# Folding the output transpose and store into the last down-projection of the FFN

A Trainium2 kernel in raw Bass, reviewed for correctness before it was run.

## The reference

~~~python
import math
import jax, jax.numpy as jnp
from jax import lax
import numpy as np
D_MODEL = 1024
BATCH = 1
SEQ = 1024
DEPTH = 1
DEC_BATCH = 8
DEC_SEQ = 1
PAST_LEN = 2048
PAGE_SIZE = 128
HEAD_DIM = 64
HEADS_PER_GROUP = 8
WINDOWS = (128, 512, 2048)
DILATIONS = (1, 4, 16)
N_GROUPS = 3
ATTN_WIDTH = N_GROUPS * HEADS_PER_GROUP * HEAD_DIM
ATTN_OUT = HEADS_PER_GROUP * HEAD_DIM
ROT_DIM = HEAD_DIM // 4
ROPE_THETA = 500000.0
MLSTM_HEADS = 8
MLSTM_DQK = 64
MLSTM_DV = 128
MLSTM_QK_WIDTH = MLSTM_HEADS * MLSTM_DQK
MLSTM_V_WIDTH = MLSTM_HEADS * MLSTM_DV
MLSTM_CHUNK = 64
D_FF = -(-8 * D_MODEL // (3 * 256)) * 256
NORM_EPS = 1e-6
SPLITS = (ATTN_WIDTH, ATTN_WIDTH, ATTN_WIDTH, MLSTM_QK_WIDTH, MLSTM_QK_WIDTH,
          MLSTM_V_WIDTH, MLSTM_V_WIDTH, 2 * MLSTM_HEADS, D_MODEL, D_MODEL)
D_IN = sum(SPLITS)
kernel_name = "hybrid_dilated_swa_mlstm_step"
def _rmsnorm(x, g):
    xf = x.astype(jnp.float32)
    y = xf * lax.rsqrt(jnp.mean(xf * xf, axis=-1, keepdims=True) + NORM_EPS)
    return (y * g.astype(jnp.float32)).astype(x.dtype)
def _rope_partial(x, pos):
    half = ROT_DIM // 2
    inv_freq = jnp.exp(-math.log(ROPE_THETA) * jnp.arange(0, ROT_DIM, 2, dtype=jnp.float32) / ROT_DIM)
    ang = pos[:, None] * inv_freq[None, :]
    cos = jnp.cos(ang)[None, :, None, :]
    sin = jnp.sin(ang)[None, :, None, :]
    xf = x.astype(jnp.float32)
    x1, x2, rest = xf[..., :half], xf[..., half:ROT_DIM], xf[..., ROT_DIM:]
    out = jnp.concatenate([x1 * cos - x2 * sin, x2 * cos + x1 * sin, rest], axis=-1)
    return out.astype(x.dtype)
def _project(x, pos, norm1_g, w_in, b_if, q_norm_g, k_norm_g):
    B, T, _ = x.shape
    h = _rmsnorm(x, norm1_g)
    z = jnp.einsum('btd,de->bte', h, w_in)
    offs = np.cumsum(SPLITS)[:-1].tolist()
    qa, ka, va, qm, km, vm, om, gif, ga, gb = jnp.split(z, offs, axis=-1)
    nh = N_GROUPS * HEADS_PER_GROUP
    qa = _rope_partial(_rmsnorm(qa.reshape(B, T, nh, HEAD_DIM), q_norm_g), pos)
    ka = _rope_partial(_rmsnorm(ka.reshape(B, T, nh, HEAD_DIM), k_norm_g), pos)
    va = va.reshape(B, T, nh, HEAD_DIM)
    grp = lambda a: a.reshape(B, T, N_GROUPS, HEADS_PER_GROUP, HEAD_DIM)
    qm = qm.reshape(B, T, MLSTM_HEADS, MLSTM_DQK) * (MLSTM_DQK ** -0.5)
    km = km.reshape(B, T, MLSTM_HEADS, MLSTM_DQK)
    vm = vm.reshape(B, T, MLSTM_HEADS, MLSTM_DV)
    gif = gif.astype(jnp.float32) + b_if.astype(jnp.float32)
    ig = gif[..., :MLSTM_HEADS]
    lf = jax.nn.log_sigmoid(gif[..., MLSTM_HEADS:])
    return grp(qa), grp(ka), grp(va), qm, km, vm, om, ig, lf, ga, gb
def _to_residues(a, d):
    B, S = a.shape[:2]
    rest = a.shape[2:]
    return a.reshape(B, S // d, d, *rest).swapaxes(1, 2).reshape(B * d, S // d, *rest)
def _from_residues(a, d, B):
    N, L = a.shape[:2]
    rest = a.shape[2:]
    return a.reshape(B, d, L, *rest).swapaxes(1, 2).reshape(B, L * d, *rest)
def _banded_causal_attention(q, k, v, span):
    N, L, H, Dh = q.shape
    blk = span
    nb = -(-L // blk)
    pad = nb * blk - L
    padf = lambda a: jnp.pad(a.astype(jnp.float32), ((0, 0), (0, pad), (0, 0), (0, 0))).reshape(N, nb, blk, H, Dh)
    qb, kb, vb = padf(q), padf(k), padf(v)
    def with_prev(a):
        prev = jnp.pad(a[:, :-1], ((0, 0), (1, 0), (0, 0), (0, 0), (0, 0)))
        return jnp.concatenate([prev, a], axis=2)
    kk, vv = with_prev(kb), with_prev(vb)
    s = jnp.einsum('nbqhd,nbkhd->nbhqk', qb, kk) * (Dh ** -0.5)
    qi = jnp.arange(blk)[:, None]
    ki = jnp.arange(2 * blk)[None, :]
    dist = qi + blk - ki
    band = (dist >= 0) & (dist <= span)
    not_before_start = (ki >= blk)[None] | (jnp.arange(nb)[:, None, None] > 0)
    mask = band[None] & not_before_start
    s = jnp.where(mask[None, :, None], s, -jnp.inf)
    lse = jax.nn.logsumexp(s, axis=-1)
    p = jnp.exp(s - lse[..., None])
    o = jnp.einsum('nbhqk,nbkhd->nbqhd', p, vv).reshape(N, nb * blk, H, Dh)[:, :L]
    lse = lse.transpose(0, 1, 3, 2).reshape(N, nb * blk, H)[:, :L]
    return o, lse
def _combine_groups(outs, lses):
    w = jax.nn.softmax(jnp.stack(lses, axis=0), axis=0)
    return jnp.einsum('gbth,gbthd->bthd', w, jnp.stack(outs, axis=0))
def _prompt_attention(qa, ka, va):
    B, S = qa.shape[:2]
    outs, lses, kvs = [], [], []
    for g in range(N_GROUPS):
        d = DILATIONS[g]
        span = WINDOWS[g] // d
        o, lse = _banded_causal_attention(_to_residues(qa[:, :, g], d), _to_residues(ka[:, :, g], d),
                                          _to_residues(va[:, :, g], d), span)
        outs.append(_from_residues(o, d, B))
        lses.append(_from_residues(lse, d, B))
        keep = min(WINDOWS[g], S)
        kvs.append(jnp.stack([ka[:, S - keep:, g], va[:, S - keep:, g]], axis=2))
    return _combine_groups(outs, lses), kvs
def _sample_attention(qa, ka, va, caches):
    T = qa.shape[1]
    outs, lses, kvs = [], [], []
    for g in range(N_GROUPS):
        d = DILATIONS[g]
        span = WINDOWS[g] // d
        cache = caches[g]
        wb = cache.shape[1]
        kvc = jnp.concatenate([cache, jnp.stack([ka[:, :, g], va[:, :, g]], axis=2).astype(cache.dtype)], axis=1)
        idx = wb + jnp.arange(T)[:, None] - jnp.arange(span + 1)[None, :] * d
        valid = idx >= 0
        kvg = jnp.take(kvc, jnp.clip(idx, 0, None), axis=1).astype(jnp.float32)
        s = jnp.einsum('bthd,btjhd->bthj', qa[:, :, g].astype(jnp.float32), kvg[:, :, :, 0]) * (HEAD_DIM ** -0.5)
        s = jnp.where(valid[None, :, None, :], s, -jnp.inf)
        lse = jax.nn.logsumexp(s, axis=-1)
        p = jnp.exp(s - lse[..., None])
        outs.append(jnp.einsum('bthj,btjhd->bthd', p, kvg[:, :, :, 1]))
        lses.append(lse)
        kvs.append(kvc[:, kvc.shape[1] - wb:])
    return _combine_groups(outs, lses), kvs
def _mlstm_chunk(carry, inputs):
    C, n, m = (c.astype(jnp.float32) for c in carry)
    q, k, v, ig, lf = inputs
    q, k, v = q.astype(jnp.float32), k.astype(jnp.float32), v.astype(jnp.float32)
    L = q.shape[1]
    b = jnp.cumsum(lf, axis=1)
    tri = jnp.tril(jnp.ones((L, L), dtype=bool))
    D = b[:, :, None, :] - b[:, None, :, :] + ig[:, None, :, :]
    D = jnp.where(tri[None, :, :, None], D, -jnp.inf)
    inter = b + m[:, None, :]
    m_t = jnp.maximum(inter, jnp.max(D, axis=2))
    w = jnp.exp(D - m_t[:, :, None, :])
    wqk = w * jnp.einsum('bthd,bshd->btsh', q, k)
    dec = jnp.exp(inter - m_t)
    num = dec[..., None] * jnp.einsum('bthd,bhde->bthe', q, C) + jnp.einsum('btsh,bshe->bthe', wqk, v)
    den = dec * jnp.einsum('bthd,bhd->bth', q, n) + jnp.sum(wqk, axis=2)
    h = num / jnp.maximum(jnp.abs(den), jnp.exp(-m_t))[..., None]
    m_new = m_t[:, -1]
    dstate = jnp.exp(b[:, -1] + m - m_new)
    ws = jnp.exp(b[:, -1:, :] - b + ig - m_new[:, None, :])
    C_new = dstate[..., None, None] * C + jnp.einsum('bsh,bshd,bshe->bhde', ws, k, v)
    n_new = dstate[..., None] * n + jnp.einsum('bsh,bshd->bhd', ws, k)
    return (C_new, n_new, m_new), h
def _mlstm_prompt(q, k, v, ig, lf):
    B, S = q.shape[:2]
    nc = S // MLSTM_CHUNK
    ch = lambda a: a.reshape(B, nc, MLSTM_CHUNK, *a.shape[2:]).swapaxes(0, 1)
    init = (jnp.zeros((B, MLSTM_HEADS, MLSTM_DQK, MLSTM_DV), jnp.float32),
            jnp.zeros((B, MLSTM_HEADS, MLSTM_DQK), jnp.float32),
            jnp.zeros((B, MLSTM_HEADS), jnp.float32))
    state, hs = lax.scan(_mlstm_chunk, init, (ch(q), ch(k), ch(v), ch(ig), ch(lf)))
    return state, hs.swapaxes(0, 1).reshape(B, S, MLSTM_HEADS, MLSTM_DV)
def _merge_and_ffn(x, o_att, h_m, om, ga, gb, w_att_out, w_m_out, w_o, norm2_g, w_gate, w_up, w_down):
    B, T, _ = x.shape
    ya = jnp.einsum('bte,ed->btd', o_att.reshape(B, T, ATTN_OUT).astype(x.dtype), w_att_out)
    hm = jax.nn.sigmoid(om) * h_m.reshape(B, T, MLSTM_V_WIDTH).astype(x.dtype)
    yb = jnp.einsum('bte,ed->btd', hm, w_m_out)
    mixed = jax.nn.sigmoid(ga) * ya + jax.nn.sigmoid(gb) * yb
    x = x + jnp.einsum('btd,de->bte', mixed, w_o)
    h = _rmsnorm(x, norm2_g)
    ff = jax.nn.silu(jnp.einsum('btd,df->btf', h, w_gate)) * jnp.einsum('btd,df->btf', h, w_up)
    return x + jnp.einsum('btf,fd->btd', ff, w_down)
def setup_inputs(seed: int = 0) -> dict:
    key = jax.random.key(seed)
    ks = jax.random.split(key, 24)
    f = jnp.float32
    nrm = jax.random.normal
    return {
        "x_prompt": nrm(ks[0], (BATCH, SEQ, D_MODEL), f),
        "x_sample": nrm(ks[1], (DEC_BATCH, DEC_SEQ, D_MODEL), f),
        "cache_kv_w128": nrm(ks[2], (DEC_BATCH, min(WINDOWS[0], PAST_LEN), 2, HEADS_PER_GROUP, HEAD_DIM), f),
        "cache_kv_w512": nrm(ks[3], (DEC_BATCH, min(WINDOWS[1], PAST_LEN), 2, HEADS_PER_GROUP, HEAD_DIM), f),
        "cache_kv_w2048": nrm(ks[4], (DEC_BATCH, min(WINDOWS[2], PAST_LEN), 2, HEADS_PER_GROUP, HEAD_DIM), f),
        "state_mlstm_C": 0.5 * nrm(ks[5], (DEC_BATCH, MLSTM_HEADS, MLSTM_DQK, MLSTM_DV), f),
        "state_mlstm_n": 0.5 * nrm(ks[6], (DEC_BATCH, MLSTM_HEADS, MLSTM_DQK), f),
        "state_mlstm_m": nrm(ks[7], (DEC_BATCH, MLSTM_HEADS), f),
        "norm1_g": 1.0 + 0.1 * nrm(ks[8], (D_MODEL,), f),
        "w_in": nrm(ks[9], (D_MODEL, D_IN), f) * D_MODEL ** -0.5,
        "b_if": jnp.concatenate([0.1 * nrm(ks[10], (MLSTM_HEADS,), f),
                                 3.0 + 0.1 * nrm(ks[11], (MLSTM_HEADS,), f)]),
        "q_norm_g": 1.0 + 0.1 * nrm(ks[12], (HEAD_DIM,), f),
        "k_norm_g": 1.0 + 0.1 * nrm(ks[13], (HEAD_DIM,), f),
        "w_att_out": nrm(ks[14], (ATTN_OUT, D_MODEL), f) * ATTN_OUT ** -0.5,
        "w_m_out": nrm(ks[15], (MLSTM_V_WIDTH, D_MODEL), f) * MLSTM_V_WIDTH ** -0.5,
        "w_o": nrm(ks[16], (D_MODEL, D_MODEL), f) * D_MODEL ** -0.5,
        "norm2_g": 1.0 + 0.1 * nrm(ks[17], (D_MODEL,), f),
        "w_gate": nrm(ks[18], (D_MODEL, D_FF), f) * D_MODEL ** -0.5,
        "w_up": nrm(ks[19], (D_MODEL, D_FF), f) * D_MODEL ** -0.5,
        "w_down": nrm(ks[20], (D_FF, D_MODEL), f) * D_FF ** -0.5,
    }
def reference(x_prompt, x_sample, cache_kv_w128, cache_kv_w512, cache_kv_w2048,
              state_mlstm_C, state_mlstm_n, state_mlstm_m,
              norm1_g, w_in, b_if, q_norm_g, k_norm_g, w_att_out, w_m_out, w_o,
              norm2_g, w_gate, w_up, w_down):
    S = x_prompt.shape[1]
    T = x_sample.shape[1]
    pos_p = jnp.arange(S, dtype=jnp.float32)
    qa, ka, va, qm, km, vm, om, ig, lf, ga, gb = _project(x_prompt, pos_p, norm1_g, w_in, b_if, q_norm_g, k_norm_g)
    o_att_p, kv_p = _prompt_attention(qa, ka, va)
    (C_p, n_p, m_p), h_p = _mlstm_prompt(qm, km, vm, ig, lf)
    y_prompt = _merge_and_ffn(x_prompt, o_att_p, h_p, om, ga, gb, w_att_out, w_m_out, w_o,
                              norm2_g, w_gate, w_up, w_down)
    pos_s = jnp.arange(T, dtype=jnp.float32) + PAST_LEN
    qa_s, ka_s, va_s, qm_s, km_s, vm_s, om_s, ig_s, lf_s, ga_s, gb_s = _project(
        x_sample, pos_s, norm1_g, w_in, b_if, q_norm_g, k_norm_g)
    o_att_s, kv_s = _sample_attention(qa_s, ka_s, va_s, (cache_kv_w128, cache_kv_w512, cache_kv_w2048))
    (C_s, n_s, m_s), h_s = _mlstm_chunk((state_mlstm_C, state_mlstm_n, state_mlstm_m),
                                        (qm_s, km_s, vm_s, ig_s, lf_s))
    y_sample = _merge_and_ffn(x_sample, o_att_s, h_s, om_s, ga_s, gb_s, w_att_out, w_m_out, w_o,
                              norm2_g, w_gate, w_up, w_down)
    return (y_prompt, y_sample, kv_p[0], kv_p[1], kv_p[2], C_p, n_p, m_p,
            kv_s[0], kv_s[1], kv_s[2], C_s, n_s, m_s)
_drawn_inputs = setup_inputs
def setup_inputs(seed=0):
    import zlib
    import numpy as np
    out = dict(_drawn_inputs(seed))
    spreads = {}
    factors = {'q_norm_g': 8.0}
    for name, (base, spread) in spreads.items():
        noise = np.random.default_rng([zlib.crc32(name.encode()), seed]).standard_normal(out[name].shape)
        drawn = base * np.exp(spread * noise) if base else spread * noise
        out[name] = __import__('jax').numpy.asarray(drawn.astype(out[name].dtype))
    for name, factor in factors.items():
        out[name] = (out[name] * factor).astype(out[name].dtype)
    return out
~~~

## The kernel before

This version passed the check below.

Parts that the change does not touch are left out, as marked.

~~~python
import math
from contextlib import ExitStack
import concourse.bass as bass
from concourse import mybir
F32 = mybir.dt.float32
F32R = mybir.dt.float32r
ALU = mybir.AluOpType
ACT = mybir.ActivationFunctionType
AX = mybir.AxisListType
P = 128
D = 1024
S = 1024
NB = 8
T = S + NB
SEG = T // 3
KD = D // P
NT = S // P
H = 8
DH = 64
DV = 128
G = 3
WINDOWS = (128, 512, 2048)
DILS = (1, 4, 16)
AW = G * H * DH
DFF = 2816
EPS = 1e-6
NEG = -1e30
SCALE = DH ** -0.5
CQM, CKM, CVM, COM = 3 * AW, 3 * AW + 512, 3 * AW + 1024, 3 * AW + 2048
CIF = COM + 1024
CGA, CGB = CIF + 16, CIF + 16 + 1024
CW = 512
RAW = 3
RING = 15
PAST = 2048
def bc(ap, shape):
    return ap.unsqueeze(len(shape) - 1).to_broadcast(shape)
STEPS = tuple(min(d, S // P) for d in DILS)
# ... lines 39 to 93 left out
    return out
class Core:
    def __init__(self, nc, t, o, top):
        self.nc, self.t, self.o, self.top = nc, t, o, top
        self.phase = None
        self.stale, self.cleared = [], []
        self.pending, self.open = [], []
        sb, sem, dram = self.sb, self.sem, self.dram
        self.ps = top.enter_context(nc.psum_tensor("ps", [P, 8, 512], F32))
        self.pieces = weight_pieces(t)
        self.raw = sb("raw", [P, RAW, CW])
        self.whi = sb("whi", [P, RING, CW], F32R)
        self.wlo = sb("wlo", [P, RING, CW], F32R)
        self.raw_in = [sem(f"raw_in{i}") for i in range(RAW)]
        self.w_hi, self.w_lo, self.w_used = sem("w_hi"), sem("w_lo"), sem("w_used")
        self.landed, at = [], [0] * RAW
        for p, parts in enumerate(self.pieces):
            at[p % RAW] += 16 * len(parts)
            self.landed.append(at[p % RAW])
        self.loaded = self.split = self.taken = 0
        self.copies = cache_copies(t, o)
        self.copied = 0
        self.cache_out = sem("cache_out")
        names = [f"b_zout{i}" for i in range(4)]
        names += ["g_mout", "c_out", "s_rows", "r_out", *(f"y_out{i}" for i in range(4)), "o_gin"]
        self.stores = {name: sem(name) for name in names}
        self.ident = sb("ident", [P, P])
        self.ones = sb("ones", [P, P])
        self.x_t = dram("x_t", (KD, P, T))
        self.z_raw = dram("z_raw", (G, 2, NB, 512))
        self.z_s = dram("z_s", (G, 3, NB, 512))
        self.m_tok = dram("m_tok", (NT, P, 3, 512))
        self.m_tr = dram("m_tr", (2, NT, P, 512))
        self.zm_s = dram("zm_s", (NB, 2048))
        self.neg_all = dram("neg_all", (NT, H, P))
        self.if_s = dram("if_s", (2, H, NB))
        self.om_s = dram("om_s", (KD, P, NB))
        self.a_tr = dram("a_tr", (G, 2, NT, P, 512))
        self.a_v = dram("a_v", (G, NT, P, 512))
        self.o_grp = dram("o_grp", (G, NT, P, 512))
        self.ml_nat = dram("ml_nat", (G, 2, S, H))
        self.cf_nat = dram("cf_nat", (G, S, 8))
        self.h_mem = dram("h_mem", (KD, P, T))
        self.gates = dram("gates", (2 * KD, P, T))
        self.att_t = dram("att_t", (4, P, T))
        self.hm_t = dram("hm_t", (KD, P, T))
        self.dve = Chain(nc.vector, sem("dve_c"))
        self.act = Chain(nc.scalar, sem("act_c"))
        self.pool = Chain(nc.gpsimd, sem("pool_c"))
# ... lines 143 to 154 left out
    def sem(self, name):
        handle = self.nc.alloc_semaphore(name=name)
        if self.phase is not None:
            self.phase.append(handle)
        return handle
    def store_sem(self, name):
        return self.stores[name]
    def end_phase(self):
        for handle in self.cleared:
            self.nc.release_semaphore(handle)
# ... lines 165 to 178 left out
    def sb(self, name, shape, dt=F32, ctx=None):
        return (ctx or self.top).enter_context(self.nc.sbuf_tensor(name, shape, dt))
    def dram(self, name, shape):
        return self.nc.dram_tensor(name, shape, F32, kind="Internal").ap()
    def load_weights(self, until):
        sp = self.nc.sync
        for p in range(self.loaded, min(until + RAW, len(self.pieces))):
            if p >= RAW:
                sp.wait_ge(self.w_lo, p - RAW + 1)
            for src, c in self.pieces[p]:
                sp.dma_start(self.raw[:, p % RAW, c:c + src.shape[1]], src).then_inc(self.raw_in[p % RAW], 16)
            self.loaded = p + 1
            while self.copied < len(self.copies) * (p + 1) // len(self.pieces):
                dst, src = self.copies[self.copied]
                sp.dma_start(dst, src).then_inc(self.cache_out, 16)
                self.copied += 1
    def split_weights(self, until):
        pool = self.nc.gpsimd
        self.clear_stale()
        for p in range(self.split, min(until, len(self.pieces))):
            pool.wait_ge(self.raw_in[p % RAW], self.landed[p])
            if p >= RING:
                pool.wait_ge(self.w_used, p - RING + 1)
            pool.tensor_copy(self.whi[:, p % RING, :], self.raw[:, p % RAW, :]).then_inc(self.w_hi, 1)
            pool.wait_ge(self.w_hi, p + 1)
            pool.tensor_tensor(self.wlo[:, p % RING, :], self.raw[:, p % RAW, :],
# ... lines 205 to 212 left out
class NormInput:
# ... lines 214 to 247 left out
    def pe(self, n):
# ... lines 249 to 255 left out
        for v in self.halves(n):
            if v >= 4:
                pe.wait_ge(self.nrm, v - 3)
            for k in range(4):
                at = (4 * (v % 2) + k) * P
                last = pe.transpose(core.ps[:, 3 + v % 4, k * P:k * P + rows], self.rows_of(n)[:, at:at + P],
                                    core.ident[0:rows, 0:rows])
            last.then_inc(self.tr, 1)
        pe.wait_ge(self.inv, n + 1)
        at = (n % 4) * P
        pe.matmul(core.ps[:, 7, at:at + rows], self.ssq[0:rows, n:n + 1].to_broadcast([rows, P]),
                  core.ident[0:rows, 0:rows], start=True, stop=True).then_inc(self.rsp, 1)
    def act(self, n):
        act, core = self.core.nc.scalar, self.core
# ... lines 270 to 280 left out
        for v in self.halves(n):
            act.wait_ge(self.tr, v + 1)
            if v >= 2:
                act.wait_ge(self.x_out[v % 2], 16 * (v // 2))
            act.activation(self.xt[:, v % 2, :].rearrange("p (k c) -> p k c", k=4)[:, :, 0:rows],
                           self.bank(v, rows), ACT.Copy).then_inc(self.xtd, 1)
        for v in self.halves(n):
            act.wait_ge(self.nrm, v + 1)
            act.activation(core.hhi[:, 4 * (v % 2):4 * (v % 2) + 4, cols],
                           self.tmp[:, v % 2, :].rearrange("p (k c) -> p k c", k=4)[:, :, 0:rows],
                           ACT.Copy).then_inc(self.hi, 1)
        if n == NT:
            act.wait_ge(self.zero, 1)
            act.wait_ge(self.hi, 2 * (NT + 1))
            act.activation(core.hs[:, :, 0:NB], core.hhi[:, :, S:T], ACT.Copy).then_inc(self.hs, 1)
    def dve(self, n):
        dve, core, ch = self.core.nc.vector, self.core, self.core.dve
# ... lines 298 to 354 left out
class Projection:
    Z = 4
    PER = NT + 1
    def __init__(self, core, c):
# ... lines 359 to 377 left out
        for u in range(self.units):
# ... lines 379 to 381 left out
            self.turned_to.append(self.turned_to[-1] + self.turned(u))
    def kind(self, u):
        c, n = divmod(u, self.PER)
        return (*self.kinds[c], n)
    def normed(self, u):
        g, x, n = self.kind(u)
        return g != "m" and x < 2 and n < NT
    def turned(self, u):
        _, x, n = self.kind(u)
        return x < 2 and n < NT
# ... lines 392 to 427 left out
    def pe(self, u, norm):
# ... lines 429 to 453 left out
        if self.valid(v) and self.turned(v):
# ... lines 455 to 458 left out
            for j in range(4):
                last = pe.transpose(ps[:, 2, j * P:(j + 1) * P], self.zt[:, v % self.Z, j * P:(j + 1) * P],
                                    core.ident[:])
            last.then_inc(self.tr, 1)
    def act_turned(self, u):
        act, v = self.core.nc.scalar, u - 3
        if self.valid(v) and self.turned(v):
            t = self.turned_to[v]
            act.wait_ge(self.tr, t + 1)
            if t >= 2:
                act.wait_ge(self.tout[t % 2], 16 * (t // 2))
            act.activation(self.tt[:, t % 2, :], self.core.ps[:, 2, :], ACT.Copy).then_inc(self.tre, 1)
    def act_root(self, u):
        act, v = self.core.nc.scalar, u - 1
# ... lines 473 to 475 left out
    def act_take(self, u):
# ... lines 477 to 486 left out
        if u >= Z:
            act.wait_ge(self.tr, self.turned_to[u - Z + 1])
            if self.done_at[u - Z]:
                act.wait_ge(self.zout[u % Z], self.done_at[u - Z])
        if n < NT:
            act.activation(self.zt[:, u % Z, :], ps[:, u % 2, :], ACT.Copy, scale=self.scale(u)).then_inc(self.ev, 1)
        else:
            act.activation(self.half[:], ps[32:32 + NB, u % 2, :], ACT.Copy, scale=self.scale(u)).then_inc(self.hlf, 1)
    def sp(self, u):
        core, sp, v = self.core, self.core.nc.sync, u - 3
# ... lines 497 to 499 left out
        for dst in self.stores(v):
            self.wait_whole(sp, v)
            sp.dma_start(dst, self.zt[0:NB if n == NT else P, v % self.Z, :]).then_inc(self.zout[v % self.Z], 16)
        if self.turned(v):
            t = self.turned_to[v]
# ... lines 505 to 528 left out
    def dve_new(self, u):
        dve = self.core.nc.vector
        if self.valid(u) and self.kind(u)[2] == NT:
            dve.wait_ge(self.hlf, u // self.PER + 1)
            dve.scalar_tensor_tensor(self.zt[0:NB, u % self.Z, :], self.core.ps[0:NB, u % 2, :], self.scale(u),
                                     self.half[:], ALU.mult, ALU.add).then_inc(self.ev, 1)
def squares(dve, ch, z, sq, st, rows):
    ch.link(dve.tensor_tensor(sq, z, z, ALU.mult))
# ... lines 537 to 549 left out
class Attention:
    ITEMS = 2 * NT
    TAIL = 2
# ... lines 553 to 588 left out
    def sp(self, u):
        core, sp = self.core, self.core.nc.sync
        for g, n in self.loads.get(u, ()):
            N = g * NT + n
# ... lines 593 to 598 left out
            for dst, src in ((self.q[:, N % 2], core.a_tr[g, 0, n].rearrange("p (j c) -> p j c", j=4)),
                             (self.k[:, N % 3], core.a_tr[g, 1, n].rearrange("p (j c) -> p j c", j=4)),
                             (self.v[:, N % 4, :], core.a_v[g, n])):
                sp.dma_start(dst, src).then_inc(self.t_in[N % 2], 16)
    def sp_last(self, u):
        core, sp = self.core, self.core.nc.sync
# ... lines 605 to 610 left out
        if j == self.ITEMS + self.TAIL - 1:
            sp.wait_ge(self.prb, (g + 1) * self.ITEMS)
            sp.wait_ge(core.act.sem, self.exps_to(g + 1))
            for src, dst in self.statistics(g):
                sp.dma_start(dst, src).then_inc(self.ml_out, 16)
    def exps_to(self, g):
        return self.exp_marks[g * self.ITEMS - 1]
# ... lines 618 to 624 left out
    def pe(self, u):
# ... lines 626 to 628 left out
        if item:
            g, w, W, n, hh = item
            N = g * NT + n
# ... lines 632 to 728 left out
    def dve_take(self, u):
# ... lines 730 to 732 left out
        if item and item[4] == 1:
            N = item[2] // 2
# ... lines 735 to 738 left out
class SampleScores:
    FIRST = 4
    R = G * 2 * NB
# ... lines 742 to 794 left out
    def dve(self, i):
# ... lines 796 to 811 left out
        dst = core.ss[:, b, g, :] if b is not None else core.sn[:, g, :]
        dve.tensor_reduce(dst, kc.rearrange("p (h c) -> p h c", h=H), AX.X, ALU.add).then_inc(self.sc, 1)
def cached_rows(core, g, b, which):
    cache = core.t[f"cache_kv_w{WINDOWS[g]}"]
# ... lines 816 to 904 left out
def load_constants(core):
# ... lines 906 to 909 left out
    for g in range(G):
        for dst, src in by_tile(core.rope[:, g], t["rope_table"][0:S, :], g):
            sp.dma_start(dst, src).then_inc(core.c_in, 16)
def constants(core):
    pool, ch, ident = core.nc.gpsimd, core.pool, core.ident
# ... lines 915 to 931 left out
class GroupMerge:
    FIRST = 6
# ... lines 934 to 953 left out
    def act(self, i):
# ... lines 955 to 964 left out
        elif i == 4:
            act.wait_ge(self.c_done, 1)
            for g in range(G):
                act.dma_start(core.cf_nat[g].rearrange("(n p) c -> p n c", p=P), self.cf[:, g]).then_inc(self.c_out, 16)
        elif i == 5:
            act.wait_ge(self.c_out, 16 * G)
            for g in range(G):
                for dst, src in by_tile(self.cr[:, g], core.cf_nat[g], g):
                    act.dma_start(dst, src).then_inc(self.c_in, 16)
        elif i == self.last + 1:
            act.wait_ge(self.added, len(self.tiles))
            act.dma_start(core.att_t[:, :, 0:S].rearrange("k p t -> p k t"), self.at[:]).then_inc(self.a_out, 16)
        for u in self.pair(i):
# ... lines 978 to 1127 left out
class Chunks:
    STEPS = 5
# ... lines 1130 to 1161 left out
    def intra_at(self, h):
        E = self.E
# ... lines 1164 to 1167 left out
    def load(self, n):
# ... lines 1169 to 1172 left out
        for dst, src in ((self.q[:, b], core.m_tr[0, n].rearrange("p (j c) -> p j c", j=4)),
                         (self.k[:, b], core.m_tr[1, n].rearrange("p (j c) -> p j c", j=4)),
                         (self.kk[:, b], core.m_tok[n, :, 0, :].rearrange("p (h c) -> p h c", h=H)),
                         (self.v[:, b, :, 0:DV], core.m_tok[n, :, 1:3, :].rearrange("p x (h c) -> p (x h) c", c=DV))):
            act.dma_start(dst, src).then_inc(self.c_in[b], 16)
    def pe(self, i):
        core, ps = self.core, self.core.ps
# ... lines 1180 to 1182 left out
        if step == 0:
            if n >= 1:
                pe.wait_ge(self.std, n + 1)
                pe.wait_ge(self.hts, n)
                pe.wait_ge(self.hts2, n)
            pe.transpose(ps[:, 7, 0:P], core.bands[:, cols], core.ident[:]).then_inc(self.xtp, 1)
            pe.wait_ge(self.c_in[b], 96 * (n // 2 + 1))
            for h in range(H):
# ... lines 1191 to 1293 left out
    def act(self, i):
# ... lines 1295 to 1333 left out
        elif step == 4:
# ... lines 1335 to 1337 left out
            act.activation(self.ht[:, 4:8, :], ps[:, 5, :].rearrange("p (i c) -> p i c", i=4),
                           ACT.Copy).then_inc(self.hts2, 1)
            act.wait_ge(self.hts, n + 1)
            act.wait_ge(self.hts2, n + 1)
# ... lines 1342 to 1346 left out
    def store_state(self):
# ... lines 1348 to 1352 left out
        with nc.allow_non_contiguous_dma(reason="the normaliser's column"):
            for two in range(2):
                rows = slice(DH * two, DH * two + DH)
                act.dma_start(dst[two], st[rows, :, 0:DV]).then_inc(self.c_out, 16)
                act.dma_start(dstn[two], st[rows, :, DV]).then_inc(self.c_out, 16)
        self.core.defer(self.c_out, 64)
        self.core.defer(self.h_out, 16 * NT)
def seg3(ap):
    return ap.rearrange("p (s c) -> p s c", s=3)
class SampleSoftmax:
    C = NB * G * H
    END = 4 + NB
# ... lines 1365 to 1386 left out
    def act(self, i):
# ... lines 1388 to 1402 left out
        elif i == self.END + 1:
            act.wait_ge(self.done, 1)
            act.dma_start(core.att_t[:, :, S:T].rearrange("k p b -> p k b"), self.ot[:]).then_inc(self.out, 16)
    def act_end(self):
# ... lines 1407 to 1412 left out
    def dve(self, i):
# ... lines 1414 to 1416 left out
        if i == 0:
            sn = core.sn[:].rearrange("b g h -> b (g h)")
            dve.tensor_tensor(self.dg[:], sn.unsqueeze(1).to_broadcast([NB, NB, G * H]),
                              bc(ident[0:NB, 0:NB], [NB, NB, G * H]), ALU.mult).then_inc(self.dgd, 1)
        elif i == 1:
            dve.wait_ge(self.bcp, 1)
# ... lines 1423 to 1446 left out
        elif i == self.END:
# ... lines 1448 to 1453 left out
            ch.wait()
            dve.tensor_tensor(ot[:], ot[:], self.rl[:], ALU.mult).then_inc(self.done, 1)
    def pe(self, i):
        core, ps, ident, C = self.core, self.core.ps, self.core.ident, self.C
# ... lines 1458 to 1481 left out
class SampleMlstm:
# ... lines 1483 to 1524 left out
    def pe_first(self):
# ... lines 1526 to 1529 left out
        for h in range(H):
            last = pe.transpose(ps[:, 6, (4 + h) * NB:(5 + h) * NB], z[:, 1024 + h * P:1024 + (h + 1) * P],
                                ident[0:NB, 0:NB])
        last.then_inc(self.tr, 1)
    def pe(self, u):
        pe, ps, core = self.core.nc.tensor, self.core.ps, self.core
# ... lines 1536 to 1576 left out
    def dve_first(self):
# ... lines 1578 to 1593 left out
        ch.link(dve.tensor_reduce(qn[:], h3(tmp[:]), AX.X, ALU.add))
        dve.wait_ge(self.tr, 1)
        q4 = ps[:, 6, 0:4 * NB].rearrange("p (j b) -> p b j", j=4)
        dve.tensor_copy(self.qd[halves[0], :, :, 0], q4[halves[0]]).then_inc(self.qdd, 1)
        dve.tensor_copy(self.qd[halves[1], :, :, 1], q4[halves[1]]).then_inc(self.qdd, 1)
        ch.link(dve.tensor_copy(self.vt[:].rearrange("p h b -> p (h b)"), ps[:, 6, 4 * NB:12 * NB]))
    def dve_second(self):
# ... lines 1601 to 1613 left out
        dve.tensor_tensor(self.dg[:].rearrange("a b x h -> a b (x h)"),
                          co[:].rearrange("a x h -> a (x h)").unsqueeze(1).to_broadcast([NB, NB, 3 * H]),
                          bc(ident[0:NB, 0:NB], [NB, NB, 3 * H]), ALU.mult).then_inc(self.dgd, 1)
        ch.link(dve.tensor_tensor(h3(kw[:]), h3(z[:, 512:1024]), bc(e3[:, 1, :], [NB, H, DH]), ALU.mult))
        dve.tensor_tensor(self.km[:], kw[:].unsqueeze(1).to_broadcast([NB, NB, 512]),
                          bc(ident[0:NB, 0:NB], [NB, NB, 512]), ALU.mult).then_inc(self.kmd, 1)
        ch.link(dve.tensor_tensor(h3(nn[:]), h3(nn[:]), bc(e3[:, 0, :], [NB, H, DH]), ALU.mult))
        dve.tensor_tensor(nn[:], nn[:], kw[:], ALU.add).then_inc(self.nd, 1)
# ... lines 1622 to 1645 left out
def project_across(core, nk, p0, cols, rhs, bank, release, waits=()):
# ... lines 1647 to 1649 left out
    for k in range(nk):
        for sem, value in waits:
            nc.tensor.wait_ge(sem, value + k)
        w_hi, w_lo = core.weight(p0 + k, cols)
        for i, (w, x) in enumerate(((w_hi, hi), (w_hi, lo), (w_lo, hi))):
# ... lines 1655 to 1705 left out
def gate_projections(core):
    sem, sb, ps = core.sem, core.sb, core.ps
    U = 2 * KD
    FIRST, PER, WIDE = 3, 6, 5
    p0 = core.taken
    core.taken += 4 * KD
    with ExitStack() as c:
# ... lines 1713 to 1738 left out
        def _(act):
            core.settle(act)
            chunks.act_init()
            for i in range(3 * U):
# ... lines 1743 to 1745 left out
                wait_segment(core, act, i, p0, mm)
                act.activation(sg[:, u % 2, s * SEG:(s + 1) * SEG], ps[:, i % 2, 0:SEG], ACT.Sigmoid).then_inc(ev, 1)
                if s == 2:
                    act.wait_ge(ev, i + 1)
                    act.dma_start(core.gates[u], sg[:, u % 2, :]).then_inc(out[u % 2], 16)
                if step(i) is not None:
                    chunks.act(step(i))
# ... lines 1753 to 1761 left out
def output_gates(core):
# ... lines 1763 to 1765 left out
    with ExitStack() as c:
# ... lines 1767 to 1790 left out
        def _(act):
            core.settle(act)
            load_h(0)
            for i in range(3 * KD):
# ... lines 1795 to 1805 left out
                if s == 2 and u >= 1:
                    act.wait_ge(om_out, 16 * u)
                act.activation(sg[:, s, :], ps[:, i % 2, 0:SEG], ACT.Sigmoid).then_inc(ev, 1)
                if s == 2:
                    act.wait_ge(ev, i + 1)
                    act.dma_start(core.om_s[u], sg[:, 2, SEG - NB:SEG]).then_inc(om_out, 16)
                    act.wait_ge(mul, i + 1)
                    act.dma_start(core.hm_t[u, :, 0:S], hm[:, u % 2, :]).then_inc(out[u % 2], 16)
# ... lines 1814 to 1830 left out
def merge_product(core, tag, src, nk, gate0):
    nc, sem, sb, acc = core.nc, core.sem, core.sb, core.acc
    R = 4
    with ExitStack() as c:
# ... lines 1835 to 1856 left out
        def _(act):
            def load_gate(u):
                act.dma_start(rw[:, u % R, :], core.gates[gate0 + u]).then_inc(r_in[u % R], 16)
            for k in range(nk):
                act.wait_ge(r_in[k % R], 16 * (k // R + 1))
                nc.scalar.activation(hi[:, k, :], rw[:, k % R, :], ACT.Copy).then_inc(his, 1)
            for u in range(R):
                act.wait_ge(los, nk - R + u + 1)
# ... lines 1865 to 1878 left out
        def _(dve):
# ... lines 1880 to 1883 left out
            for u in range(KD):
# ... lines 1885 to 1889 left out
                else:
                    nc.vector.tensor_tensor(seg3(rw[:, u % R, :]), banks(core, u), seg3(rw[:, u % R, :]),
                                            ALU.mult).then_inc(add, 1)
                    dve.wait_ge(add, u + 1)
                    nc.vector.tensor_tensor(acc[:, u, :], acc[:, u, :], rw[:, u % R, :], ALU.add).then_inc(ev, 1)
                if sample:
                    sample.dve(u)
# ... lines 1897 to 1906 left out
def output_projection(core):
    nc, t, sem, sb, acc = core.nc, core.t, core.sem, core.sb, core.acc
    with ExitStack() as c:
# ... lines 1910 to 1918 left out
        def _(sp):
            with nc.allow_non_contiguous_dma(reason="1024 gains"):
                sp.dma_start(core.g2[:], t["norm2_g"].rearrange("(k p) -> p k", p=P)).then_inc(g_in, 16)
            for k in range(KD):
                sp.wait_ge(los, k + 1)
                sp.dma_start(acc[:, k, :], core.x_t[k]).then_inc(x_in[k // 2], 16)
            core.load_weights(core.taken + 8)
            sp.wait_ge(g_in, 16)
# ... lines 1927 to 1930 left out
        def _(act):
            for k in range(KD):
                nc.scalar.activation(hi[:, k, :], acc[:, k, :], ACT.Copy).then_inc(his, 1)
            for u in range(KD):
                act.wait_ge(ev, u + 1)
                if u >= 2:
                    act.wait_ge(sum_sq, u - 1)
                nc.scalar.activation(sq[:] if u else core.ssq[:], acc[:, u, :], ACT.Square).then_inc(sqd, 1)
        @block.vector
        def _(dve):
# ... lines 1941 to 1945 left out
            for k in range(KD):
                dve.wait_ge(his, k + 1)
                nc.vector.tensor_tensor(lo[:, k, :], acc[:, k, :], hi[:, k, :].bitcast(F32), ALU.subtract).then_inc(los, 1)
            for u in range(KD):
                units.wait(dve, u)
                dve.wait_ge(x_in[u // 2], 32)
                nc.vector.tensor_tensor(seg3(acc[:, u, :]), seg3(acc[:, u, :]), banks(core, u), ALU.add).then_inc(ev, 1)
                if u >= 2:
                    add_squares(u - 1)
            add_squares(KD - 1)
        @block.tensor
        def _(pe):
            for u in range(KD):
                if u >= 2:
                    pe.wait_ge(ev, u - 1)
                units.product(pe, u, (hi, lo), los)
def ffn(core):
    nc, sem, sb, acc, ps = core.nc, core.sem, core.sb, core.acc, core.ps
    hi, lo, rs = core.h2hi, core.h2lo, core.ssq
    J = DFF // 256
    p0 = core.taken
    core.taken += J * (KD + 4)
    with ExitStack() as c:
        sg = sb("ff_sg", [P, T], ctx=c)
        fh = sb("ff_hi", [P, 2, 2, T], F32R, c)
        fl = sb("ff_lo", [P, 2, 2, T], F32R, c)
        mm, scl, sil, mul, his, los, add = (sem(f"ff_{x}") for x in ("mm", "scl", "sil", "mul", "hi", "lo", "add"))
        nhi, nlo, tot, var, std = (sem(f"ff_n{x}") for x in ("hi", "lo", "tot", "var", "std"))
        block = c.enter_context(nc.Block())
        def first(j):
            return p0 + j * (KD + 4) - (4 if j else 0)
        def first_down(j):
            return first(j + 1) + KD if j < J - 1 else p0 + J * (KD + 4) - 4
        order = []
        for j in range(J + 1):
            if j < J:
                order += [("gu", j, m) for m in range(4)]
            if j >= 1:
                order += [("dn", j - 1, m) for m in range(KD)]
        index = {x: i for i, x in enumerate(order)}
        ends = {}
        n = 0
        for i, (kind, j, m) in enumerate(order):
            frees = (kind == "gu" and m == 3) or (kind == "dn" and m in (3, 7))
            if not frees:
                n += 1
            ends[i] = (frees, n)
        def complete(eng, x):
            kind, j, m = x
            frees, count = ends[index[x]]
            if not frees:
                eng.wait_ge(mm, count)
            elif kind == "gu":
                eng.wait_ge(core.w_used, first(j) + KD)
            else:
                eng.wait_ge(core.w_used, first_down(j) + (2 if m == 3 else 4))
        def taken(eng, i):
            kind, j, m = order[i]
            if kind == "dn":
                eng.wait_ge(add, KD * j + m + 1)
            elif m % 2 == 0:
                eng.wait_ge(scl, 2 * j + m // 2 + 1)
            else:
                eng.wait_ge(mul, 2 * j + m // 2 + 1)
        def res(i):
            return ps[:, 3 * (i % 2):3 * (i % 2) + 3, 0:SEG]
        @block.sync
        def _(sp):
            core.load_weights(core.taken + 8)
        @block.gpsimd
        def _(pool):
            core.split_weights(core.taken + 8)
        @block.tensor
        def _(pe):
            for i, (kind, j, m) in enumerate(order):
                if i == 1:
                    for s in range(3):
                        last = nc.tensor.matmul(ps[:, 3 + s, 0:SEG], core.ones[:], rs[:, s * SEG:(s + 1) * SEG],
                                                start=True, stop=True)
                    last.then_inc(tot, 1)
                    pe.wait_ge(var, 1)
                if i >= 2:
                    taken(pe, i - 2)
                frees = ends[i][0]
                if kind == "gu":
                    waits = [(core.w_lo, first(j) + 1)] if m == 0 else []
                    if i == 0:
                        waits.append((nlo, 1))
                    tile, up = divmod(m, 2)
                    at = 256 * up + P * tile
                    last = project_across(core, KD, first(j), slice(at, at + P), (hi, lo), 3 * (i % 2), frees, waits)
                else:
                    p = first_down(j) + (0 if m < 4 else 2)
                    waits = [(core.w_lo, p + 1)] if m % 4 == 0 else []
                    if m == 0:
                        waits.append((los, 2 * j + 1))
                    last = project_across(core, 2, p, slice(P * (m % 4), P * (m % 4) + P),
                                          (fh[:, j % 2], fl[:, j % 2]), 3 * (i % 2), frees, waits)
                if not frees:
                    last.then_inc(mm, 1)
        @block.scalar
        def _(act):
            for k in range(KD):
                nc.scalar.activation(hi[:, k, :], acc[:, k, :], ACT.Copy, scale=core.g2[:, k:k + 1]).then_inc(nhi, 1)
            act.wait_ge(var, 1)
            nc.scalar.activation(rs[:], rs[:], ACT.Sqrt).then_inc(std, 1)
            for j in range(J):
                for tile in range(2):
                    v = 2 * j + tile
                    act.wait_ge(scl, v + 1)
                    nc.scalar.activation(sg[:], sg[:], ACT.Silu).then_inc(sil, 1)
                    act.wait_ge(mul, v + 1)
                    if j >= 2:
                        complete(act, ("dn", j - 2, 7))
                    nc.scalar.activation(fh[:, j % 2, tile, :], sg[:], ACT.Copy).then_inc(his, 1)
        @block.vector
        def _(dve):
            ch = core.dve
            def split(v):
                j, tile = divmod(v, 2)
                gate, up = ("gu", j, 2 * tile), ("gu", j, 2 * tile + 1)
                complete(dve, gate)
                if v >= 1:
                    dve.wait_ge(los, v)
                nc.vector.tensor_tensor(seg3(sg[:]), seg3(rs[:]), res(index[gate]), ALU.mult).then_inc(scl, 1)
                dve.wait_ge(sil, v + 1)
                ch.link(nc.vector.tensor_tensor(sg[:], sg[:], rs[:], ALU.mult))
                complete(dve, up)
                nc.vector.tensor_tensor(seg3(sg[:]), seg3(sg[:]), res(index[up]), ALU.mult).then_inc(mul, 1)
                dve.wait_ge(his, v + 1)
                nc.vector.tensor_tensor(fl[:, j % 2, tile, :], sg[:], fh[:, j % 2, tile, :].bitcast(F32),
                                        ALU.subtract).then_inc(los, 1)
            for k in range(KD):
                dve.wait_ge(nhi, k + 1)
                nc.vector.scalar_tensor_tensor(lo[:, k, :], acc[:, k, :], core.g2[:, k:k + 1], hi[:, k, :].bitcast(F32),
                                               ALU.mult, ALU.subtract).then_inc(nlo, 1)
            dve.wait_ge(tot, 1)
            nc.vector.tensor_scalar(seg3(rs[:]), ps[:, 3:6, 0:SEG], 1.0 / D, EPS, ALU.mult, ALU.add).then_inc(var, 1)
            dve.wait_ge(std, 1)
            ch.link(nc.vector.reciprocal(rs[:], rs[:]))
            for j in range(J + 1):
                if j < J:
                    split(2 * j)
                    split(2 * j + 1)
                if j >= 1:
                    for m in range(KD):
                        x = ("dn", j - 1, m)
                        complete(dve, x)
                        if j >= 2:
                            dve.wait_ge(add, KD * (j - 2) + m + 1)
                        nc.vector.tensor_tensor(seg3(acc[:, m, :]), seg3(acc[:, m, :]), res(index[x]),
                                                ALU.add).then_inc(add, 1)
def store_output(core):
    nc, o, sem, sb, acc, ps = core.nc, core.o, core.sem, core.sb, core.acc, core.ps
    with ExitStack() as c:
        yt = sb("y_t", [P, 4, D], ctx=c)
        tr, ea, ev = sem("y_tr"), sem("y_ea"), sem("y_ev")
        out = [core.store_sem(f"y_out{i}") for i in range(4)]
        block = c.enter_context(nc.Block())
        @block.tensor
        def _(pe):
            for n in range(NT + 1):
                cols = P if n < NT else NB
                if n >= 2:
                    pe.wait_ge(ea, n - 1)
                    pe.wait_ge(ev, n - 1)
                for k in range(KD):
                    last = nc.tensor.transpose(ps[0:cols, 2 * (n % 2) + k // 4, (k % 4) * P:(k % 4 + 1) * P],
                                               acc[:, k, n * P:n * P + cols], core.ident[:])
                last.then_inc(tr, 1)
        def half(n, k):
            rows = P if n < NT else NB
            return yt[0:rows, n % 4, k * 512:(k + 1) * 512], ps[0:rows, 2 * (n % 2) + k, :]
        @block.scalar
        def _(act):
            for n in range(NT + 1):
                act.wait_ge(tr, n + 1)
                if n >= 4:
                    act.wait_ge(out[n % 4], 16 * (n // 4))
                nc.scalar.activation(*half(n, 0), ACT.Copy).then_inc(ea, 1)
        @block.vector
        def _(dve):
            for n in range(NT + 1):
                dve.wait_ge(tr, n + 1)
                if n >= 4:
                    dve.wait_ge(out[n % 4], 16 * (n // 4))
                nc.vector.tensor_copy(*half(n, 1)).then_inc(ev, 1)
        @block.sync
        def _(sp):
            for n in range(NT + 1):
                sp.wait_ge(ea, n + 1)
                sp.wait_ge(ev, n + 1)
                dst = o[0][0, n * P:(n + 1) * P, :] if n < NT else o[1].rearrange("b s d -> (b s) d")
                rows = P if n < NT else NB
                sp.dma_start(dst, yt[0:rows, n % 4, :]).then_inc(out[n % 4], 16)
            for i in range(4):
                sp.wait_ge(out[i], 16 * (NT // 4 + (i == 0)))
            sp.wait_ge(core.cache_out, 16 * len(core.copies))
def program(nc, t, o):
    with ExitStack() as top:
        core = Core(nc, t, o, top)
        with ExitStack() as ch:
            core.front(ch)
            core.ss = core.sb("ss", [P, NB, G, H], ctx=ch)
            core.sn = core.sb("sn", [NB, G, H], ctx=ch)
            core.end_phase()
            core.c_in, core.ident_set, core.mask_set = (core.sem(x) for x in ("c_in", "ident_set", "mask_set"))
            with ExitStack() as cm:
                core.bands = core.sb("bands", [P, S], ctx=cm)
                project(core)
                core.end_phase()
                gate_projections(core)
                core.end_phase()
            output_gates(core)
            core.end_phase()
        with ExitStack() as ca:
            core.acc = core.sb("acc", [P, KD, T], ctx=ca)
            core.g2 = core.sb("g2", [P, KD], ctx=ca)
            merge_product(core, "f", core.att_t, 4, 0)
            core.end_phase()
            merge_product(core, "m", core.hm_t, KD, KD)
            core.end_phase()
            core.ssq = core.sb("sumsq", [P, T], ctx=ca)
            output_projection(core)
            core.end_phase()
            core.h2hi = core.sb("h2hi", [P, KD, T], F32R, ca)
            core.h2lo = core.sb("h2lo", [P, KD, T], F32R, ca)
            ffn(core)
            core.end_phase()
            store_output(core)
def rope_tables():
    import numpy as np
    half = DH // 8
    pos = np.concatenate([np.arange(S), [PAST]]).astype(np.float32)
    freq = np.exp(np.float32(-math.log(500000.0)) * np.arange(0, 2 * half, 2, dtype=np.float32) / np.float32(2 * half))
    ang = pos[:, None] * freq[None, :].astype(np.float32)
    c, s = np.cos(ang), np.sin(ang)
    return np.concatenate([c, c, -s, s], axis=1).astype(np.float32)
def alternate_mask():
    import numpy as np
    q, k = np.arange(P)[:, None], np.arange(P)[None, :]
    return np.where((q >= k) & ((q - k) % 2 == 0), 0.0, NEG).astype(np.float32)
_INS = ["x_prompt", "x_sample", "cache_kv_w128", "cache_kv_w512", "cache_kv_w2048", "state_mlstm_C", "state_mlstm_n",
        "state_mlstm_m", "norm1_g", "w_in", "b_if", "q_norm_g", "k_norm_g", "w_att_out", "w_m_out", "w_o", "norm2_g",
        "w_gate", "w_up", "w_down"]
_OUTS = [(1, S, D), (NB, 1, D)] + [(1, min(w, S), 2, H, DH) for w in WINDOWS] + \
    [(1, H, DH, DV), (1, H, DH), (1, H)] + [(NB, w, 2, H, DH) for w in WINDOWS] + \
    [(NB, H, DH, DV), (NB, H, DH), (NB, H)]
def kernel(**inputs):
    import numpy as _np
    import concourse.bacc as _bacc
    from concourse.bass_utils import run_bass_kernel_spmd as _run
    nc = _bacc.Bacc("TRN2", target_bir_lowering=False, num_devices=1)
    arrays = {f"in_{n}": _np.ascontiguousarray(inputs[n]) for n in _INS}
    arrays["in_rope_table"], arrays["in_mask_halves"] = rope_tables(), alternate_mask()
    t = {n[3:]: nc.dram_tensor(n, a.shape, mybir.dt.from_np(a.dtype), kind="ExternalInput").ap()
         for n, a in arrays.items()}
    o = [nc.dram_tensor(f"out_{i}", s, F32, kind="ExternalOutput").ap() for i, s in enumerate(_OUTS)]
# ... lines 2204 to 2207 left out
~~~

## The change

The separate `store_output` phase is removed, and its work moves into the `ffn` block so that it overlaps the final down-projection. As soon as feature tile `k` of `acc` has its last addition, TensorE turns its eight token tiles into PSUM banks 6 and 7. ScalarE and VectorE evacuate one bank each, and SP stores the two halves as column strips of `y_prompt`. No new SBUF is needed: even tiles are staged in `sg`, odd tiles in `core.raw`, and the eight sample rows in `rs`.

~~~diff
--- before.py
+++ after.py
@@ -114,9 +114,9 @@
         self.copies = cache_copies(t, o)
         self.copied = 0
         self.cache_out = sem("cache_out")
         names = [f"b_zout{i}" for i in range(4)]
-        names += ["g_mout", "c_out", "s_rows", "r_out", *(f"y_out{i}" for i in range(4)), "o_gin"]
+        names += ["g_mout", "c_out", "s_rows", "r_out", "y_out0", "y_out1", "y_nout", "o_gin"]
         self.stores = {name: sem(name) for name in names}
         self.ident = sb("ident", [P, P])
         self.ones = sb("ones", [P, P])
         self.x_t = dram("x_t", (KD, P, T))
@@ -1970,8 +1970,11 @@
         fh = sb("ff_hi", [P, 2, 2, T], F32R, c)
         fl = sb("ff_lo", [P, 2, 2, T], F32R, c)
         mm, scl, sil, mul, his, los, add = (sem(f"ff_{x}") for x in ("mm", "scl", "sil", "mul", "hi", "lo", "add"))
         nhi, nlo, tot, var, std = (sem(f"ff_n{x}") for x in ("hi", "lo", "tot", "var", "std"))
+        ytr, ya, yv, yn = (sem(f"y_{x}") for x in ("tr", "a", "v", "new"))
+        out = [core.store_sem(f"y_out{i}") for i in range(2)]
+        new_out = core.store_sem("y_nout")
         block = c.enter_context(nc.Block())
         def first(j):
             return p0 + j * (KD + 4) - (4 if j else 0)
         def first_down(j):
@@ -2008,11 +2011,39 @@
             else:
                 eng.wait_ge(mul, 2 * j + m // 2 + 1)
         def res(i):
             return ps[:, 3 * (i % 2):3 * (i % 2) + 3, 0:SEG]
+        o, ident = core.o, core.ident
+        LAST = KD * (J - 1)
+        def turn(pe, k):
+            pe.wait_ge(add, LAST + k + 1)
+            if k:
+                pe.wait_ge(ya, k)
+                pe.wait_ge(yv, k)
+            for n in range(NT):
+                last = pe.transpose(ps[:, 6 + n // 4, (n % 4) * P:(n % 4 + 1) * P], acc[:, k, n * P:(n + 1) * P], ident[:])
+            last.then_inc(ytr, 1)
+        def turned(k, half):
+            return core.raw[:, half, :] if k % 2 else sg[:, 512 * half:512 * half + 512]
+        def free(eng, k):
+            if k >= 2:
+                eng.wait_ge(out[k % 2], 32 * (k // 2))
+        new = rs[0:NB, 0:D]
         @block.sync
         def _(sp):
             core.load_weights(core.taken + 8)
+            y = o[0][0].rearrange("(a n p) (k c) -> k a p n c", a=2, p=P, c=P)
+            for k in range(KD):
+                for half, done in enumerate((ya, yv)):
+                    sp.wait_ge(done, k + 1)
+                    sp.dma_start(y[k, half], turned(k, half).rearrange("p (n c) -> p n c", c=P)).then_inc(
+                        out[k % 2], 16)
+            sp.wait_ge(yn, 1)
+            sp.dma_start(o[1].rearrange("b s d -> (b s) d"), new).then_inc(new_out, 16)
+            for i in range(2):
+                sp.wait_ge(out[i], 16 * KD)
+            sp.wait_ge(new_out, 16)
+            sp.wait_ge(core.cache_out, 16 * len(core.copies))
         @block.gpsimd
         def _(pool):
             core.split_weights(core.taken + 8)
         @block.tensor
@@ -2042,8 +2073,14 @@
                     last = project_across(core, 2, p, slice(P * (m % 4), P * (m % 4) + P),
                                           (fh[:, j % 2], fl[:, j % 2]), 3 * (i % 2), frees, waits)
                 if not frees:
                     last.then_inc(mm, 1)
+                if kind == "dn" and j == J - 1 and m:
+                    turn(pe, m - 1)
+            turn(pe, KD - 1)
+            for k in range(KD):
+                last = nc.tensor.transpose(ps[0:NB, k // 4, (k % 4) * P:(k % 4 + 1) * P], acc[:, k, S:T], ident[:])
+            last.then_inc(ytr, 1)
         @block.scalar
         def _(act):
             for k in range(KD):
                 nc.scalar.activation(hi[:, k, :], acc[:, k, :], ACT.Copy, scale=core.g2[:, k:k + 1]).then_inc(nhi, 1)
@@ -2057,8 +2094,14 @@
                     act.wait_ge(mul, v + 1)
                     if j >= 2:
                         complete(act, ("dn", j - 2, 7))
                     nc.scalar.activation(fh[:, j % 2, tile, :], sg[:], ACT.Copy).then_inc(his, 1)
+            for k in range(KD):
+                act.wait_ge(ytr, k + 1)
+                free(act, k)
+                nc.scalar.activation(turned(k, 0), ps[:, 6, :], ACT.Copy).then_inc(ya, 1)
+            act.wait_ge(ytr, KD + 1)
+            nc.scalar.activation(new.rearrange("b (a c) -> b a c", a=2), ps[0:NB, 0:2, :], ACT.Copy).then_inc(yn, 1)
         @block.vector
         def _(dve):
             ch = core.dve
             def split(v):
@@ -2094,54 +2137,15 @@
                         if j >= 2:
                             dve.wait_ge(add, KD * (j - 2) + m + 1)
                         nc.vector.tensor_tensor(seg3(acc[:, m, :]), seg3(acc[:, m, :]), res(index[x]),
                                                 ALU.add).then_inc(add, 1)
-def store_output(core):
-    nc, o, sem, sb, acc, ps = core.nc, core.o, core.sem, core.sb, core.acc, core.ps
-    with ExitStack() as c:
-        yt = sb("y_t", [P, 4, D], ctx=c)
-        tr, ea, ev = sem("y_tr"), sem("y_ea"), sem("y_ev")
-        out = [core.store_sem(f"y_out{i}") for i in range(4)]
-        block = c.enter_context(nc.Block())
-        @block.tensor
-        def _(pe):
-            for n in range(NT + 1):
-                cols = P if n < NT else NB
-                if n >= 2:
-                    pe.wait_ge(ea, n - 1)
-                    pe.wait_ge(ev, n - 1)
-                for k in range(KD):
-                    last = nc.tensor.transpose(ps[0:cols, 2 * (n % 2) + k // 4, (k % 4) * P:(k % 4 + 1) * P],
-                                               acc[:, k, n * P:n * P + cols], core.ident[:])
-                last.then_inc(tr, 1)
-        def half(n, k):
-            rows = P if n < NT else NB
-            return yt[0:rows, n % 4, k * 512:(k + 1) * 512], ps[0:rows, 2 * (n % 2) + k, :]
-        @block.scalar
-        def _(act):
-            for n in range(NT + 1):
-                act.wait_ge(tr, n + 1)
-                if n >= 4:
-                    act.wait_ge(out[n % 4], 16 * (n // 4))
-                nc.scalar.activation(*half(n, 0), ACT.Copy).then_inc(ea, 1)
-        @block.vector
-        def _(dve):
-            for n in range(NT + 1):
-                dve.wait_ge(tr, n + 1)
-                if n >= 4:
-                    dve.wait_ge(out[n % 4], 16 * (n // 4))
-                nc.vector.tensor_copy(*half(n, 1)).then_inc(ev, 1)
-        @block.sync
-        def _(sp):
-            for n in range(NT + 1):
-                sp.wait_ge(ea, n + 1)
-                sp.wait_ge(ev, n + 1)
-                dst = o[0][0, n * P:(n + 1) * P, :] if n < NT else o[1].rearrange("b s d -> (b s) d")
-                rows = P if n < NT else NB
-                sp.dma_start(dst, yt[0:rows, n % 4, :]).then_inc(out[n % 4], 16)
-            for i in range(4):
-                sp.wait_ge(out[i], 16 * (NT // 4 + (i == 0)))
-            sp.wait_ge(core.cache_out, 16 * len(core.copies))
+                        if j == J and m:
+                            dve.wait_ge(ytr, m)
+                            free(dve, m - 1)
+                            nc.vector.tensor_copy(turned(m - 1, 1), ps[:, 7, :]).then_inc(yv, 1)
+            dve.wait_ge(ytr, KD)
+            free(dve, KD - 1)
+            nc.vector.tensor_copy(turned(KD - 1, 1), ps[:, 7, :]).then_inc(yv, 1)
 def program(nc, t, o):
     with ExitStack() as top:
         core = Core(nc, t, o, top)
         with ExitStack() as ch:
@@ -2171,9 +2175,8 @@
             core.h2hi = core.sb("h2hi", [P, KD, T], F32R, ca)
             core.h2lo = core.sb("h2lo", [P, KD, T], F32R, ca)
             ffn(core)
             core.end_phase()
-            store_output(core)
 def rope_tables():
     import numpy as np
     half = DH // 8
     pos = np.concatenate([np.arange(S), [PAST]]).astype(np.float32)
~~~

## The check

The check is the build for the chip, then a run in the instruction-level simulator with its race detector on. The run must end, and the outputs must be finite and agree with the reference within bounds. The ways it can end:

A. it passes
B. a data race: two accesses to the same memory (SBUF, PSUM or DRAM) that nothing orders, a PSUM bank conflict among them
C. a semaphore race: a wait that different increments can meet, or an increment or clear that is not ordered with a wait and can change what the wait sees
D. deadlock or hang: instructions wait on each other for ever, whether the build finds the cycle, the simulator stops, or the run times out
E. NaN or inf turns up in an output or on the way
F. wrong values: finite, but they differ from the reference by more than the check allows
G. a read of memory that was never written or still holds another tile's data, or an access out of bounds
H. the build refuses the kernel: no space, an operand or instruction that the hardware rules do not allow, or a check of the builder such as low-precision accumulation
I. the chip stops the program with an error

## The review, before the run

**Staging in `core.raw` (least trusted).** `turned(k, half)` returns `core.raw[:, half, :]` for odd `k`, so k=1 overwrites raw slots 0 and 1. SP's weight DMAs also write those slots, and Pool reads them in `split_weights`. Pool must therefore be finished with both.

ACT writes after `act.wait_ge(ytr, k + 1)`, which is ytr ≥ 2. DVE writes after `dve.wait_ge(ytr, m)` with m=2. `free` does nothing for k < 2. Everything rests on what PE knew at `turn(pe, 1)`, which it runs right after product m=2 of the last `dn`.

Let N be the number of pieces. With J=11, `first_down(10)` is p0+128 = N-4. Products m=0..3 use pieces N-4 and N-3, and m=4..7 use N-2 and N-1. The only `w_lo` waits come from `if m % 4 == 0`. At m=0 PE waits for N-3 and N-2, a count that covers pieces up to index N-3. At m=4 it waits for N-1 and N.

So `turn(pe, 1)` precedes the wait covering pieces N-2 and N-1. Their slots are (N-2)%3 and (N-1)%3, two of the three, so at least one is slot 0 or 1 whatever N is. The other waits on the path (`add` ≥ 82, `ya` ≥ 1, `yv` ≥ 1) come from DVE and ACT, which in this block never wait on Pool or on SP's loads. `w_used` orders Pool after PE, the wrong direction.

Pool's read of that slot, and the weight DMA filling it, are therefore unordered with the k=1 copy. Pool will usually be far ahead because the ring holds 15 pieces, so the values would probably be right. A detector that follows required counts must still report it. k=3, 5 and 7 come after the m=4 wait and are safe.

**Staging in `sg`.** The last readers are ACT's copy into `fh` and DVE's subtract for v=21. PE waits for `los` 21 and 22 in `dn(10,0)`, and ytr follows, so this is ordered. 1024 of the 1032 columns are used.

**`rs` as `new`.** DVE's last read of `rs` is in split(21), before all the adds of the last `dn`. ACT writes after ytr = 9. Safe.

**PSUM.** Products use banks 0–5 and the turns use 6 and 7. `turn` waits for `ya` ≥ k and `yv` ≥ k before reuse. The sample transposes reuse banks 0 and 1 after `add` ≥ 88, hence after DVE read `res(130)`. ACT then reads two fully written banks.

**`acc`.** `turn(k)` waits for `LAST + k + 1` = 81+k, exactly the add of `("dn", 10, k)`.

**Semaphores.** Each `out[i]` receives 4 × 32 = 128 = 16·KD. `free` waits for 32·(k//2), both stores of every earlier use. A later half-0 store is issued only after ACT has seen that count, so a store running ahead cannot satisfy DVE's wait early. ytr reaches 9, ya and yv reach 8. `y_nout` is declared among the stores.

**Deadlock.** DVE does add m, then waits for ytr = m, which needs product m and add m-1. PE's next product needs the add two units back and, through the `turn(pe, m-1)` ahead of it, the `ya` and `yv` copies of tile m-2, of which DVE makes its own before add m. SP finishes loading weights without needing any new semaphore. No cycle.

**Layout.** Row = half·512 + n·128 + p and column = k·128 + c on both sides. The DRAM view `y[k, half]` is [128, 4, 128] with a contiguous last dim. The sample rows match the old store. The final waits still cover `cache_out`.

**Numerics and space.** The same fp32 transposes and copies are used, and SBUF use falls.

The remaining doubt is whether the detector credits increments beyond the awaited count. If it does, Pool's lead would hide the race.

A 0.24, B 0.66, C 0.03, D 0.02, E 0.005, F 0.015, G 0.01, H 0.015, I 0.005.

Forecast: B.

## The result

The version failed with a data race.

~~~text
RaceCondition: Single-core race (core 0)
WRITE(raw) without proper synchronization with prior op READ(raw) which is Pool instruction #663, but this WRITE is only synchronized with Pool instructions through #661.
Prior Instruction I-17605 :  PL TensorTensor wait:S[w_hi]>=323 out=[dt.float32r@wlo_set+3584:[[7680, 128], [1, 512]]] in=[dt.float32@raw_set+512:[[1536, 128], [1, 512]], dt.float32@whi_set+3584:[[7680, 128], [1, 512]]] op=AluOpType.subtract  update:S[w_lo]++1
Current Instruction I-23383 : DVE TensorCopy wait:S[y_tr]>=2 out=[dt.float32@raw_set+512:[[1536, 128], [1, 512]]] in=[dt.float32@ps_set+3584:[[4096, 128], [1, 512]]]  update:S[y_v]++1
~~~

## The repair

A later version passed the same check. Against the failing version:

~~~diff
--- before.py
+++ after.py
@@ -2021,18 +2021,20 @@
                 pe.wait_ge(yv, k)
             for n in range(NT):
                 last = pe.transpose(ps[:, 6 + n // 4, (n % 4) * P:(n % 4 + 1) * P], acc[:, k, n * P:(n + 1) * P], ident[:])
             last.then_inc(ytr, 1)
         def turned(k, half):
             return core.raw[:, half, :] if k % 2 else sg[:, 512 * half:512 * half + 512]
         def free(eng, k):
             if k >= 2:
                 eng.wait_ge(out[k % 2], 32 * (k // 2))
+            elif k:
+                eng.wait_ge(core.w_lo, len(core.pieces))
         new = rs[0:NB, 0:D]
         @block.sync
         def _(sp):
             core.load_weights(core.taken + 8)
             y = o[0][0].rearrange("(a n p) (k c) -> k a p n c", a=2, p=P, c=P)
             for k in range(KD):
                 for half, done in enumerate((ya, yv)):
                     sp.wait_ge(done, k + 1)
                     sp.dma_start(y[k, half], turned(k, half).rearrange("p (n c) -> p n c", c=P)).then_inc(
~~~

## Why

The odd feature tiles are staged in the weight buffer: `return core.raw[:, half, :] if k % 2 else sg[:, 512 * half:512 * half + 512]`. For k=1, ACT writes raw slot 0 and DVE writes raw slot 1. `free` adds no wait for them, because its only wait stands under `if k >= 2:`. Each write therefore rests only on `ytr` ≥ 2, and so on what PE had waited for when it ran `turn(pe, 1)`, just after product m=2 of the last `dn`.

Both instructions in the message can be identified from the code.

- **Pool, the prior read.** It waits for `S[w_hi]>=323`, and `split_weights` waits for `p + 1`, so this is piece 322. Its slot is 322 % 3 = 1, which is `raw_set+512`. Its ring place is 322 % 15 = 7, which is `wlo_set+3584` (7 × 512).
- **DVE, the current write.** It waits for `S[y_tr]>=2`, reads `ps_set+3584` (bank 7) and writes `raw_set+512`. That is the k=1, half=1 copy, made in the loop trip m=2.

Call the number of pieces N. In the last down-projection `first_down(10)` is N-4. At m=0 the wait `(core.w_lo, p + 1)` goes through `wait_ge(sem, value + k)` for k = 0 and 1, so PE waits for N-3 and N-2. The waits for N-1 and N come only at m=4, after `turn(pe, 1)`.

The tool says that the write is ordered through Pool #661, while the read is #663. At two Pool instructions per piece, #661 is the subtract of piece 321, that is `w_lo` ≥ 322. This equals N-2 if N is 324. N is inferred here, because `weight_pieces` is not shown. On that reading pieces 322 and 323 lie in slots 1 and 2. The only k=1 staging slot still exposed is slot 1, the one DVE writes. Slot 0 last held piece 321, which is covered.

No other wait on the path supplies the order. `add`, `ya` and `yv` come from DVE and ACT, neither of which had waited for Pool's last pieces. `w_used` makes Pool wait for PE, which is the opposite direction.

The repair adds `elif k:` with `eng.wait_ge(core.w_lo, len(core.pieces))` to `free`. Because of the earlier branch it acts only for k=1, and it acts in both ACT and DVE. When `w_lo` has reached the number of pieces, the last subtract has completed.

- Each subtract follows its own `tensor_copy` through `pool.wait_ge(self.w_hi, p + 1)`.
- Each `tensor_copy` follows the landed load through `pool.wait_ge(self.raw_in[p % RAW], self.landed[p])`.

All readers and all fillers of `raw` are therefore finished before the first staged write into `raw`. This is a cure and does not merely silence the check. k=3, 5 and 7 need nothing more: they wait for the stores of earlier odd tiles, and PE has passed the m=4 wait by then.

The wait closes no cycle. Taking N as 324, piece 323 needs `w_used` ≥ 309, which is met once piece 308 is released. That piece belongs to the last gate/up products, before this `dn`. The repaired version passed.

Those two lines are the whole repair. For N=324 ACT's copy of the wait looks unnecessary, since slot 0 was already covered; no run of a version with the wait in DVE alone is shown. The evidence does not show how far ahead Pool really was, or whether any value came out wrong.

## On a chip

The missing order is real on a chip: the skill's architecture overview says that the engines run in parallel and synchronise only through semaphores, and no awaited count covers this pair. If Pool or the weight load ran late, transposed output would enter the split of a `w_down` piece, or the load would overwrite staged output. By the code Pool may be well ahead, with `RING = 15`, so the harm would probably be rare; no run shown measured it.

## The review in hindsight

The forecast was right and named the mechanism. The deciding step was to ask what `ytr` ≥ 2 proves about Pool: "So `turn(pe, 1)` precedes the wait covering pieces N-2 and N-1." It worked modulo 3 without knowing N, and concluded that slot 0 or 1 must be exposed.

The tool bears this out: the reader is piece 322 in slot 1, and the order stops one subtract short of it. The tool's words "only synchronized with Pool instructions through #661" also settle the doubt left open at the end. The detector went by established order, and any lead that Pool had did not hide the race.

The review spoke of the k=1 copy as a whole. With N inferred as 324, only the DVE half is exposed. The list of pieces is left out, so that could not be counted beforehand.

## What to carry to other kernels

When a buffer owned by a load pipeline is reused as staging at the end of a kernel, find the last reader and the last filler of each slot, and name the wait by which the new writer learns that both are done. Count the semaphore value that wait actually requires: here PE's order covered `w_lo` up to one piece short of the slot's last reader. A reuse guard written for later trips, such as `if k >= 2`, leaves the first use of each buffer to be ordered against its previous owner by something else.
